# A change to a kernel

A Trainium2 kernel in raw Bass. Each change is traced through the code before it is run; then its result is given, and at the end why.

## The inputs

From the reference program:

~~~python
D_MODEL = 1024
BATCH = 1
SEQ = 256
DEPTH = 1
CONV_CH = D_MODEL
CONV_WIDTH = 31
N_HEADS = 16
HEAD_DIM = 64
ATTN_DIM = N_HEADS * HEAD_DIM
DILATION_GROUPS = ((128, 1), (512, 4), (2048, 16))
ATTN_BLOCK = 128
D_FF = 2816
FFN_CONV_WIDTH = 3
EPS = 1e-6
SPLITS = (2 * CONV_CH, 2 * CONV_CH + ATTN_DIM, 2 * CONV_CH + 2 * ATTN_DIM, 2 * CONV_CH + 3 * ATTN_DIM)
IN_COLS = 2 * CONV_CH + 3 * ATTN_DIM + 2 * D_MODEL
MLA_HEADS = 8
MLA_NOPE_DIM = 64
MLA_ROPE_DIM = 32
MLA_QK_DIM = MLA_NOPE_DIM + MLA_ROPE_DIM
MLA_V_DIM = 64
MLA_WIDTH = MLA_HEADS * MLA_V_DIM
MLA_Q_RANK = 384
MLA_KV_RANK = 256
ROPE_THETA = 10000.0
Q_BLOCK = 128
GLA_HEADS = 4
GLA_DV = D_MODEL // 2
GLA_DK = GLA_DV // 2
GLA_HEAD_K = GLA_DK // GLA_HEADS
GLA_HEAD_V = GLA_DV // GLA_HEADS
GLA_GATE_RANK = 16
GLA_GATE_TAU = 16.0
GLA_CHUNK = 64
D_FF_2 = -(-8 * D_MODEL // (3 * 256)) * 256
NORM_EPS = 1e-6
D_IN = sum(IN_SIZES)
_drawn_inputs = setup_inputs
def setup_inputs(seed=0):
    out = dict(first_inputs(seed))
    for name, value in second_inputs(seed + 1).items():
        if name != "x":
            out[name + "_2"] = value
    return out
def setup_inputs(seed=0):
    import zlib
    import numpy as np
    out = dict(_drawn_inputs(seed))
    spreads = {}
    factors = {'gate_b': 8.0,
     'conv_b': 2.963,
     'q_norm_g': 3.24,
     'k_norm_g': 2.852,
     'ffn_conv_b': 3.359,
     'ln_mix_2': 4.66,
     'mla_norm_cq_2': 8.0,
     'mla_norm_ckv_2': 8.0,
     'gla_b_gate_2': 5.179,
     'gla_norm_2': 8.0,
     'ln_ffn_2': 13.862,
     'final_norm_2': 8.072}
    for name, (base, spread) in spreads.items():
        noise = np.random.default_rng([zlib.crc32(name.encode()), seed]).standard_normal(out[name].shape)
        drawn = base * np.exp(spread * noise) if base else spread * noise
        out[name] = __import__('jax').numpy.asarray(drawn.astype(out[name].dtype))
    for name, factor in factors.items():
        out[name] = (out[name] * factor).astype(out[name].dtype)
    return out
~~~

## The kernel

This version passes the check below. Parts that the changes do not touch are left out, as marked.

~~~python
from contextlib import ExitStack
import numpy as np
import concourse.bass as bass
from concourse import mybir
F32 = mybir.dt.float32
F32R = mybir.dt.float32r
I32 = mybir.dt.int32
ALU = mybir.AluOpType
ACT = mybir.ActivationFunctionType
P = 128
S = 256
D = 1024
KD = D // P
FT = 22
# ... lines 15 to 35 left out
def stream_jobs():
# ... lines 37 to 49 left out
    for i in range(KD):
        add(("ao", i), "w_attn_out", rng(i * P), KD)
# ... lines 52 to 72 left out
        add(("qn", i), "mla_w_uq_2", rng(192 * i, 64) + rng(192 * i + 96, 64), 3)
    for i in range(2):
        add(("qr", i), "mla_w_uq_2", sum((rng(96 * (4 * i + h) + 64, 32) for h in range(4)), []), 3)
        add(("qrs", i), "mla_w_uq_2",
            sum((rng(96 * (4 * i + h) + 80, 16) + rng(96 * (4 * i + h) + 64, 16) for h in range(4)), []), 3)
    for i in range(4):
        add(("kn", i), "mla_w_ukv_2", rng(256 * i, 64) + rng(256 * i + 128, 64), 2)
    add(("mv", 0), "mla_w_ukv_2", sum((rng(128 * h + 64, 64) for h in range(MH)), []), 2)
    for i in range(4):
        add(("og", i), "w_in_2", rng(1712 + i * P), KD)
    for i in range(16):
        add(("g2", i), "w_in_2", rng(2224 + i * P), KD)
    for i in range(KD):
        add(("go", i), "gla_w_o_2", rng(i * P), 4)
    for i in range(KD):
        add(("mo", i), "mla_w_o_2", rng(i * P), 4)
    for i in range(KD):
        add(("wo2", i), "w_out_2", rng(i * P), KD)
    for i in range(FT):
        add(("fg", i), "ffn_w_gate_2", rng(i * P), KD)
        add(("fu", i), "ffn_w_up_2", rng(i * P), KD)
    for i in range(KD):
        add(("fd", i), "ffn_w_down_2", rng(i * P), FT)
    return jobs
def place_jobs():
    at, out = 0, []
    for key, name, cols, kt in stream_jobs():
        w = len(cols) // P
        at += -at % w
        out.append((key, name, cols, kt, at))
        at += kt * w
    return out, -(-at // CB)
VECS = [("norm1_g", 8), ("gate_b", 16), ("conv_b", 8), ("conv_norm_g", 8), ("qg", 1), ("kg", 1),
        ("norm2_g", 8), ("ffn_conv_b", 44), ("ln_mix_2", 8), ("mla_norm_cq_2", 3), ("mla_norm_ckv_2", 2),
        ("gla_b_gate_2", 2), ("gla_norm_2", 1), ("ln_ffn_2", 8), ("final_norm_2", 8),
        ("conv_w", 31 * 8), ("ffn_conv_w", 3 * 44), ("inv", 1), ("sgn", 1), ("eps", 1), ("one", 1), ("sel", P)]
def vec_at():
    at, out = 0, {}
    for n, w in VECS:
        out[n] = at
        at += w
    return out, at
BEHIND = (("uv", 1), ("ckv", 0), ("fu", 1))
def milestones():
    placed, _ = place_jobs()
    where, final = {}, {}
    for key, _, cols, kt, at in placed:
        w = len(cols) // P
        where[key] = (kt, at, w)
        for k in range(kt):
            final[(at + k * w) // CB] = (key, k)
    n, ends, used, blocks = 0, {}, {}, {}
    for key, (kt, at, w) in where.items():
        for k in range(kt):
            c = (at + k * w) // CB
            if final[c] == (key, k) or k == kt - 1 or key in BEHIND:
                n += 1
                blocks[key, k] = n
                if final[c] == (key, k):
                    used[c] = n
        ends[key] = n
    return where, ends, used, blocks
CONV_V = (0, 2, 3, 5, 7)
CONV_G = (1, 4, 6)
CONV_END = 56
def conv_plan():
    beside = [{}, {}]
    done = []
    chains = [[], []]
    owed = [0.0, 0.0]
    def some(n, side, count, c):
        out = beside[n].setdefault(c, [])
        was = len(out)
        while count > 0 and chains[n]:
            for ch in chains[n][:side]:
                out.append((ch[0], ch[1]))
                ch[1] += 1
                if ch[1] == 31:
                    chains[n].remove(ch)
                    done.append((ch[0], c))
                count -= 1
        return len(out) - was
# ... lines 155 to 161 stand in the diff
            chains[i in CONV_G].append([i, 0])
    for n, side in enumerate((2, 1)):
        some(n, side, 1000, CONV_END + 1)
    return beside[0], beside[1], done
NORMS = {"n1": (8, 0, 0), "cs": (8, 1, 0), "n2": (8, 0, 1), "mix": (8, 1, 0), "cq": (3, 0, 1), "ckv": (2, 1, 0),
         "ffn": (8, 0, 0), "fin": (8, 1, 1)}
SQ_AT = {"cq": 0, "ckv": 2}
NT_AT = {"cq": 3, "ckv": 0}
def norm_counts():
    steps = {"sq": lambda k, n: n, "add": lambda k, n: max(n - 2, 0), "sum": lambda k, n: 1, "rms": lambda k, n: 1,
             "nt": lambda k, n: n * (k not in ("cs", "fin")), "nhi": lambda k, n: n * (k not in ("cs", "fin")),
             "nlv": lambda k, n: (n + 1) // 2 * (k not in ("cs", "fin")),
             "nlg": lambda k, n: n // 2 * (k not in ("cs", "fin")),
             "xgh": lambda k, n: n * (k in ("n2", "mix", "ffn")), "xgl": lambda k, n: n * (k in ("n2", "mix", "ffn"))}
    out = {}
    for what, step in steps.items():
        total, out[what] = 0, {}
        for k, (n, _, _) in NORMS.items():
            out[what][k] = total
            total += step(k, n)
    return out
def sq_slot(inst, i):
    return SQ_AT.get(inst, 0) + (0 if inst == "ckv" else (i - 1) % NSQ)
def nt_slot(inst, i):
    return (NT_AT.get(inst, 0) + i) % NSQ
GLA_AFTER = {("qn", 2): 1, ("qrs", 0): 2, ("kn", 1): 3, ("mv", 0): 4, ("og", 0): 5, ("og", 1): 6, ("og", 2): 7,
             ("og", 3): 8, ("g2", 0): 9, ("g2", 1): 10, ("g2", 2): 11, ("g2", 3): 12, ("g2", 4): 13, ("g2", 5): 14,
             ("g2", 6): 15}
def attention_fills(heads, jobs):
    left, out = list(jobs), []
    for n in range(heads + 5):
        many = 1 + (len(left) > heads + 5 - n)
        out.append(left[:many])
        left = left[many:]
    return out
def two_blocks(nc, ws, x, vecs, pos, w_gate2, tabs, masks, out):
    V, NV = vec_at()
    _, n_chunks = place_jobs()
    WHERE, ENDS, USED, BLOCKS = milestones()
    TAPS_V, TAPS_G, CONV_DONE = conv_plan()
    CONV_ORDER = [i for i, _ in CONV_DONE]
    def first_chunk(key):
        return WHERE[key][1] // CB
    def last_chunk(key):
        kt, at, w = WHERE[key]
        return (at + kt * w - 1) // CB
    def ahead(c):
        return min(2 if c == 0 else c + AHEAD, n_chunks - 1)
    with ExitStack() as st:
        def sem(name):
            return st.enter_context(nc.semaphore(name))
        def sb(c, name, shape, dt=F32):
            return c.enter_context(nc.sbuf_tensor(name, shape, dt))
        px = [st.enter_context(nc.psum_tensor(f"px{i}", [P, 512], F32)) for i in range(8)]
        raw = sb(st, "raw", [P, NRAW, CW])
        whi = sb(st, "whi", [P, NSL, CW], F32R)
        wlo = sb(st, "wlo", [P, NSL, CW], F32R)
        X = sb(st, "X", [P, KD, S])
        hx = sb(st, "hx", [P, KD, 2, S], F32R)
        vc = sb(st, "vc", [P, NV])
        hb = sb(st, "hb", [P, 16])
        cw5 = sb(st, "cw5", [P, 31 * 8])
        qg8 = sb(st, "qg8", [P, 1])
        cg5 = sb(st, "cg5", [P, 8])
        ones = sb(st, "ones", [P, P])
        bd = sb(st, "bd", [P, P])
        ident = sb(st, "ident", [P, P])
        rope = sb(st, "rope", [P, 4, S])
        wg2 = sb(st, "wg2", [80, S])
        caus = sb(st, "caus", [P, S])
        rst = sb(st, "rst", [P, 2, 512])
        sq = sb(st, "sq", [P, NSQ, S])
        sqa = sb(st, "sqa", [P, 2, S])
        with ExitStack() as c:
            Q = sb(c, "Q", [P, KD, S])
            K = sb(c, "K", [P, KD, S])
            VT = sb(c, "VT", [P, 2, D])
            GA = sb(c, "GA", [P, KD, S])
            GB = sb(c, "GB", [P, KD, S])
            CI = sb(c, "CI", [P, KD, S + 30])
# ... lines 242 to 303 left out
        HX, AX, FX, AX2 = pairs(hx, KD), pairs(ax, KD), pairs(fx, FT), pairs(ax2, 4)
# ... lines 305 to 340 left out
        ACC = {i: px[3][:, S * (n % 2):S * (n % 2) + S] for n, i in enumerate(CONV_V)}
        TAP = {}
        for s_, plan in ((s_tapv, TAPS_V), (s_tapg, TAPS_G)):
            n = 0
            for c in sorted(plan):
                for i, j in plan[c]:
                    n += s_ is s_tapv or j > 0
                    TAP[i, j] = (s_, n)
# ... lines 349 to 371 left out
        def _(e):
            uses, turn, seen = [0] * 8, {}, [-1]
            JOBS, SMALL, VALUES, LINEAR = (0, 1, 2, 3), (4, 5, 6), (7,), (4, 5, 6, 7)
            FEW = (0, 1, 2)
# ... lines 376 to 384 left out
            def job(key, xs, ready=None, rings=None):
                kt, at_, w = WHERE[key]
                rings = rings or (JOBS, JOBS)
                banks = [take((key, t), rings[t]) for t in range(1 if w == 1 else 2)]
                for k in range(kt):
                    if ready:
                        ready(k)
                    c, o = (at_ + k * w) // CB, (at_ + k * w) % CB * P
                    if c != seen[0]:
                        seen[0] = c
                        e.wait_ge(*LOW[c])
                    H, L = whi[:, c % NSL, o:o + w * P], wlo[:, c % NSL, o:o + w * P]
                    xh, xl = xs[k]
                    first, end = k == 0, k == kt - 1
                    if w == 1:
                        b = banks[0]
                        e.matmul(b[:, 0:S], H, xh, start=first, stop=False)
                        e.matmul(b[:, 0:S], H, xl, start=False, stop=False)
                        m = e.matmul(b[:, 0:S], L, xh, start=False, stop=end)
                    else:
                        for t in range(2):
                            b, ts = banks[t], slice(t * P, t * P + P)
                            e.matmul(b[:, :], xh[:, ts], H, start=first, stop=False)
                            e.matmul(b[:, :], xh[:, ts], L, start=False, stop=False)
                            m = e.matmul(b[:, :], xl[:, ts], H, start=False, stop=end)
                    if (key, k) in BLOCKS:
                        m.then_inc(s_mm, 1)
            def sums(inst, ring=SMALL):
                n, half, _ = NORMS[inst]
                b = take(("sum", inst), ring)
                e.wait_ge(s_con, 1)
                if n > 2:
                    e.wait_ge(s_add, FROM["add"][inst] + n - 2)
                else:
                    e.wait_ge(s_sq, FROM["sq"][inst] + 1)
                e.matmul(b[:, 0:S], ones[:, :], sqa[:, half, :], start=True, stop=False, skip_group_check=True)
                e.wait_ge(s_sq, FROM["sq"][inst] + n)
                e.matmul(b[:, 0:S], ones[:, :], sq[:, sq_slot(inst, n - 1), :], start=False, stop=True,
                         skip_group_check=True).then_inc(s_sum, 1)
            def normed(inst):
                def ready(k):
                    if k % 2:
                        e.wait_ge(s_nlg, FROM["nlg"][inst] + k // 2 + 1)
                    else:
                        e.wait_ge(s_nlv, FROM["nlv"][inst] + k // 2 + 1)
                return ready
            def scores(a, h, parts):
                b = take(("sc", a, h), SMALL)
                n = 2 * len(parts)
                i = 0
                for q_, k_ in parts:
                    for o_, x_, y_ in ((b[:, 0:S], q_[:, P:S], k_[:, 0:S]), (b[:, S:S + P], q_[:, 0:P], k_[:, 0:P])):
                        i += 1
                        m = e.matmul(o_, x_, y_, start=(i == 1), stop=(i >= n - 1), skip_group_check=True)
                m.then_inc(s_sc[a], 1)
            def turn_probs(a, h, sP_):
                j = h % 3
                b = take(("tr", a, h), SMALL)
                e.wait_ge(s_nrm[a], h + 1)
                e.wait_ge(s_con, 6)
                e.transpose(b[:, 0:P], sP_[:, j, S:384], ident[:, :])
                e.transpose(b[:, P:S], sP_[:, j, 0:P], ident[:, :])
                e.transpose(b[:, S:384], sP_[:, j, P:S], ident[:, :]).then_inc(s_tr[a], 1)
            pair = {}
            def values(a, h, vt, sT_):
                j, o = h % 2, 64 * (h % 2)
                if h % 2 == 0:
                    pair[0] = take(("pv", a, h // 2), VALUES)
                b = pair[0]
                e.wait_ge(*BANK["tr", a, h])
                e.matmul(b[o:o + 64, 0:S], vt[:, 0, 64 * h:64 * h + 64], sT_[:, j, 0:S], start=True, stop=False,
                         skip_group_check=True)
                e.matmul(b[o:o + 64, P:S], vt[:, 1, 64 * h:64 * h + 64], sT_[:, j, S:384], start=False, stop=True,
                         skip_group_check=True).then_inc(s_pv[a], 1)
            def head_sums(m):
                b = take(("hs", m), SMALL)
                e.wait_ge(s_hsq, m + 1)
                e.wait_ge(s_con, 5)
                e.matmul(b[:, 0:S], bd[:, :], hsq[:, m % 3, :], start=True, stop=True).then_inc(s_hsum, 1)
            sums("n1")
            for i in range(KD):
                job(("ag", i), HX, normed("n1") if i == 0 else None, rings=(FEW,))
                job(("av", i), HX, rings=(FEW,))
            for n in range(2):
                job(("v", n), HX, rings=(FEW, SMALL))
            def qkg(m):
                job(QKG[m], HX, rings=(FEW,))
                if 0 <= m - 2 < 16:
                    head_sums(m - 2)
            for m in range(10):
                qkg(m)
            for n in range(NH + 5):
                if n < NH:
                    o, j = 64 * (n % 2), n // 2
                    e.wait_ge(s_hsc, 2 * j + 2)
                    if n == 0:
                        for key in (("v", 0), ("v", 1)):
                            for t in range(2):
                                e.wait_ge(*BANK[key, t])
                    scores(0, n, [(Q[o:o + 64, j, :], K[o:o + 64, j, :])])
                for m in FILL1[n]:
                    qkg(m)
                if 0 <= n - 5 < NH:
                    values(0, n - 5, VT, sT)
                if 0 <= n - 4 < NH:
                    turn_probs(0, n - 4, sP)
            def heads_out(k):
                e.wait_ge(*BANK["pv", 0, k])
            e.wait_ge(*TAP[CONV_V[-1], 30])
            for i in range(KD):
                job(("ao", i), AX, heads_out if i == 0 else None)
                if i == 2:
                    sums("cs")
            def conv_out(k):
                e.wait_ge(s_clo, k + 1)
            for i in range(KD):
                job(("co", i), HX, conv_out if i == 0 else None)
            def mixed(k):
                e.wait_ge(s_mixh[0], k + 1)
                e.wait_ge(s_mixl[0], k + 1)
            for i in range(KD):
                job(("wo", i), AX, mixed if i == 0 else None)
            def gained(inst):
                def ready(k):
                    e.wait_ge(s_xgl, FROM["xgl"][inst] + k + 1)
                return ready
            def ffn(f):
                kg, ku, kdn, inst, _, _, after, _ = FFNS[f]
                job((kg, 0), HX, gained(inst))
                sums(inst)
                job((ku, 0), HX)
                job((kg, 1), HX)
                job((ku, 1), HX)
                for i in range(2, FT):
                    job((kg, i), HX, normed(inst) if i == 2 else None)
                    job((ku, i), HX)
                def gated(k):
                    if k < FT - 2:
                        e.wait_ge(s_flg[f], k + 1)
                    else:
                        e.wait_ge(s_flv[f], k - FT + 3)
                for i in range(KD):
                    job((kdn, i), FX, gated if i == 0 else None)
            ffn(0)
            job(("cq", 0), HX, gained("mix"))
            sums("mix")
            job(("cq", 1), HX)
            job(("cq", 2), HX)
            job(("ckv", 0), HX)
            job(("ckv", 1), HX, normed("mix"))
            sums("cq")
            job(("kr", 0), HX)
            sums("ckv")
            job(("gq", 0), HX)
            b = take("dl", SMALL)
            e.wait_ge(s_glr, 1)
            e.wait_ge(s_wg2, 16)
            e.matmul(b[:, 0:S], wg2[64:80, 0:P], glr[64:80, :], start=True, stop=True, skip_group_check=True)
            e.matmul(b[:, S:2 * S], wg2[64:80, P:2 * P], glr[64:80, :], start=False, stop=True,
                     skip_group_check=True).then_inc(s_dl, 1)
            b = take("rk", SMALL)
            e.wait_ge(*BANK[("kr", 0), 0])
            e.matmul(b[:, 0:S], vc[0:64, V["sel"]:V["sel"] + P], glr[0:64, :], start=True, stop=True).then_inc(s_rk, 1)
            for key in (("gq", 1), ("gk", 0), ("gk", 1), ("gv", 0)):
                job(key, HX)
            def products(n):
                if n == 0:
                    q_, k_ = gq, gk
                else:
                    q_, k_ = QL[n % 2], KL[n % 2]
                bs = [take(("pr", n, par), LINEAR) for par in range(2)]
                if n == 0:
                    for key in (("gq", 0), ("gq", 1), ("gk", 0), ("gk", 1)):
                        e.wait_ge(*BANK[key, 0])
                else:
                    e.wait_ge(s_ql, n)
                    e.wait_ge(s_kl, n)
                for par in range(2):
                    o = 64 * par
                    for i in range(4):
                        p_, t = i // 2, i % 2
                        m = e.matmul(bs[par][:, i * P:i * P + P], k_[o:o + 64, p_, t * P:t * P + P],
                                     q_[o:o + 64, p_, t * P:t * P + P], start=(i == 0), stop=True, skip_group_check=True)
                m.then_inc(s_pr, 1)
            def turn_keys():
                b = take("tk", LINEAR)
                e.wait_ge(s_dk, 1)
                for t in range(2):
                    for p_ in range(2):
                        m = e.transpose(b[:, t * S + p_ * P:t * S + p_ * P + P], KL[1][:, p_, t * P:t * P + P], ident[:, :])
                m.then_inc(s_tk, 1)
            def chunk_sums():
                bs = [take(("cu", ci), LINEAR) for ci in range(3)]
                e.wait_ge(*BANK["tk"])
# ... lines 579 to 627 left out
            for i in range(4):
                job(("qn", i), CX[0:3], ready if i == 0 else None)
                linear(("qn", i))
            for i in range(2):
                job(("qr", i), CX[0:3])
                job(("qrs", i), CX[0:3])
                linear(("qrs", i))
            ready = normed("ckv")
            for i in range(4):
                job(("kn", i), CX[3:5], ready if i == 0 else None)
                linear(("kn", i))
            job(("mv", 0), CX[3:5])
            linear(("mv", 0))
            for i in range(4):
                job(("og", i), HX)
                linear(("og", i))
            def late(key):
# ... lines 645 to 647 left out
                job(key, CX[0:4] if key[0] == "go" else HX)
# ... lines 649 to 672 left out
            for i in range(KD):
                job(("mo", i), AX2, heads2_out if i == 0 else None)
# ... lines 675 to 677 left out
            for i in range(KD):
                job(("wo2", i), MX, mixed2 if i == 0 else None)
# ... lines 680 to 682 left out
        def _(e):
# ... lines 684 to 734 left out
            def products(c):
                for i, j in TAPS_G.get(c, ()):
# ... lines 737 to 742 left out
                    else:
                        if j > 4:
                            e.wait_ge(*TAP[i, j - 4])
                        elif i != CONV_G[0]:
                            e.wait_ge(*TAP[CONV_G[CONV_G.index(i) - 1], 30])
# ... lines 748 to 751 left out
            def conv_square(c):
                for n, i in conv_squares.get(c, ()):
                    e.wait_ge(*TAP[i, 30])
# ... lines 755 to 837 left out
            for i in range(KD):
                beside(("ao", i))
# ... lines 840 to 845 left out
                elif i == 2:
                    conv_square(CONV_END + 2)
                    e.wait_ge(*TAP[CONV_ORDER[-1], 30])
# ... lines 849 to 862 left out
            for i in range(KD):
                beside(("co", i))
                split_high(0, i, GA, ax[:, i, 0, :], ENDS["ao", 7])
# ... lines 866 to 1090 left out
        def _(e):
# ... lines 1092 to 1139 left out
            def taps(c):
                for i, j in TAPS_V.get(c, ()):
                    a, w = CI[:, i, j:j + S], cw5[:, j * 8 + i:j * 8 + i + 1]
                    if j == 0:
# ... lines 1144 to 1146 left out
                        if i in CONV_V[2:]:
                            e.wait_ge(*TAP[CONV_V[CONV_V.index(i) - 2], 30])
                        e.tensor_scalar(ACC[i], a, w, vec("conv_b", i), ALU.mult, ALU.add).then_inc(s_tapv, 1)
                    else:
                        e.wait_ge(*TAP[i, j - 1])
# ... lines 1152 to 1218 left out
            for i in range(KD):
                beside(("ao", i))
# ... lines 1221 to 1226 left out
                e.wait_ge(s_mm, ENDS["ao", i])
                e.wait_ge(*BANK[("g", 8 + i), 0])
                e.scalar_tensor_tensor(out=GB[:, i, :], in0=GB[:, i, :], scalar=1.0, in1=px_of[("ao", i), 0][:, 0:S],
                                       op0=ALU.add, op1=ALU.mult).then_inc(BANK[("ao", i), 0][0], 1)
# ... lines 1231 to 1246 left out
            for i in range(KD):
                beside(("co", i))
                e.wait_ge(*BANK[("g", i), 0])
                mix(0, ("co", i), i, GA, GB, ("ao", i))
# ... lines 1251 to 1549 left out
        def _(e):
# ... lines 1551 to 1590 left out
            def taps(c):
                for i, j in TAPS_G.get(c, ()):
                    if j:
                        e.wait_ge(s_prod, PROD[i, j])
                        if j > 1:
                            e.wait_ge(*TAP[i, j - 1])
# ... lines 1597 to 1626 left out
            beside(("ao", 0))
# ... lines 1628 to 1632 left out
            for i in range(1, KD):
                beside(("ao", i))
# ... lines 1635 to 1640 left out
            for i in range(KD):
                split_low(0, i, GA, ax[:, i, 1, :], ax[:, i, 0, :], ENDS["ao", 7])
# ... lines 1643 to 1807 left out
~~~

## The check

Each version is built for the chip and then run in the instruction-level simulator with its race detector on. The run must end, and the outputs must be finite and agree with the reference within bounds. A version can fail by a data race, a semaphore race, a deadlock, NaN or inf, wrong values, a read of memory that it has not written, or a refusal by the build. The simulator fills memory that was never written with NaN and refuses most reads of bytes that still belong to an earlier tile.

## Change 1, to the kernel above

~~~diff
--- before.py
+++ after.py
@@ -155,7 +155,8 @@
     for c in range(CONV_END + 1):
         quota = (2.8, 2.0 if c < 24 else 1.7)
         for n, side in enumerate((2, 1)):
-            owed[n] += quota[n]
+            if chains[n]:
+                owed[n] += quota[n]
             owed[n] -= some(n, side, int(owed[n]), c)
         if c < 16 and c % 2:
             i = c // 2
~~~

### Trace

1. One hunk, in `conv_plan`. `owed[n] += quota[n]` now runs only when `chains[n]` is non-empty. It alters `beside[0]`, `beside[1]` (TAPS_V, TAPS_G), `done` (CONV_DONE, CONV_ORDER), and through them the TAP values on s_tapv, `conv_squares`, and the chunk beside which each tap on CI and on ACC (px[3]) is issued. No shape, buffer or instruction is added.

2. Chains are appended after the taps of chunk c, at odd c < 16, with i = c // 2. Vector list: 0 at c=1, 2 at c=5, 3 at c=7, 5 at c=11, 7 at c=15. GpSimd list: 1 at c=3, 4 at c=9, 6 at c=13.

3. Old vector plan: owed is 2.8 at c=0 and 5.6 at c=1 with no chain. At c=2 owed is 8.4, giving taps (0,0..7). New plan: owed stays 0 through c=1; c=2 gives 2.8, two taps; c=3 gives 3.6, three taps; c=4 3.4, three; c=5 3.2, three. From c=6 two chains run, and `some` emits pairs, so owed can overshoot by one and is repaid. The list stays non-empty until all is done, so the plan lags by 5.6 taps throughout.

4. Vector totals: 5 × 31 = 155 taps. Old credit is 2.8(c+1), which reaches 155 near c=55, inside CONV_END = 56. New credit at c=56 is 55 × 2.8 = 154. About one tap is left, and `some(n, side, 1000, CONV_END + 1)` places it at chunk 57. The last chain is channel 7, since it joins only when a front place frees.

5. GpSimd totals: 3 × 31 = 93. Old credit: 24 × 2.0 = 48 by c=23, then 1.7 each; 45 more needs 27 chunks, so it ends at c=50, with channel 6 last. New credit: c=4..23 gives 40, c=24..56 gives 33 × 1.7 = 56.1, total 96.1. 53 more needs 32 chunks (54.4), so channel 6 ends at c=55. Nothing is left for chunk 57 on this side.

6. Completion chunks. GpSimd: channel 1 moves from c=15 (32) to c=19; channel 4 from c=32 (48+15.3) to c=36 (40+22.1); channel 6 from 50 to 55. Vector: chain 0 had about 16 taps at c=5 and now has 11; the pair then gives 1.4 each, so it ends near c=20 instead of c=16. The later ones shift by two to four chunks. Channel 7 ends at 56 or 57. CONV_ORDER still ends 6, 7, though the early order of 0 and 1 may swap.

7. Do the semaphore values follow the plan? TAP is rebuilt by `for c in sorted(plan): for i, j in plan[c]`, which includes key 57, so `TAP[CONV_V[-1], 30]` exists and equals 155 as before. The value is reached only if the vector stream calls `taps(57)`. The lines that call `taps` and define `beside` are left out. The flush at `CONV_END + 1` and the call `conv_square(CONV_END + 2)` show the streams are laid out for entries past 56.

8. Does px[3] get reused too early? PE uses `rings=(FEW,)` (banks 0-2), SMALL and VALUES during the conv phase, and `e.wait_ge(*TAP[CONV_V[-1], 30])` stands before the first ("ao", i) job on JOBS, which includes bank 3. A later last tap delays that wait without weakening it.

9. ACC halves: a new chain starts with `e.wait_ge(*TAP[CONV_V[CONV_V.index(i) - 2], 30])`. With side=2 a third chain starts only after one of the front two is removed. Chain 0 leads 2 by 11 taps, and each later chain trails its partner, so chains end in order 0, 2, 3, 5, 7 and the awaited tap 30 is always issued earlier in the same stream. No self-wait arises. Within a chain `e.wait_ge(*TAP[i, j - 1])` holds.

10. GpSimd chains: products wait `TAP[i, j - 4]` or the previous channel's tap 30; the adds wait `s_prod >= PROD[i, j]`. Both engines walk the same TAPS_G by chunk, one chain at a time, so each wait names something earlier in plan order. Bursts are smaller than the old first burst of 10 at c=4.

11. Is CI[:, i] read before it is written? The first tap of channels 0 and 1 stays at c=2 and c=4; all others start at the same chunk or later. The waits at j == 0 are left out; later issue cannot undercut them.

12. Squares: `conv_square` waits `TAP[i, 30]` keyed from CONV_DONE; channel 6 done at 55 must fall on a called chunk. The construction of `conv_squares` is left out. The final item is guarded by `e.wait_ge(*TAP[CONV_ORDER[-1], 30])`. A swap in order alters only the summation order.

13. No printed line shows a fault. The arithmetic per channel is unchanged and all waits are derived from the plan. The riskiest new access is the late vector tap (7,30) on px[3] near chunk 57, closed against PE by `e.wait_ge(*TAP[CONV_V[-1], 30])`. The residual risk is a deadlock from two completions crowding the last chunks in unprinted lines. The version should pass.

Verdict before the run: it passes the check (chance of passing: 80 in 100).

### Result

The version deadlocked.

~~~text
DeadlockException: Deadlock detected!
simulate(): machine quiescent with 7 timeline(s) still parked — deadlock:
  Core 0: PE waits for DVE, DVE waits for PE.
  Core 0: PE is stuck at I-1701 (EventSemaphore, just before kernel.py:402): s_tapv (Sem139) is 153 and must be >= 155. DVE I-10733 (TensorScalarPtr, kernel.py:1153) would add 1, but comes 2 instructions after I-10730, where DVE is stuck; 1 more instruction would add to it.
  Core 0: DVE is stuck at I-10730 (EventSemaphore, just before kernel.py:1230): s_mm (Sem118) is 56 and must be >= 57. PE I-1733 (Matmult, kernel.py:404) would add 1, but comes 25 instructions after I-1701, where PE is stuck; 261 more instructions would add to it.
  Core 0: ACT is stuck at I-8320 (Activation, kernel.py:693): s_mm (Sem118) is 56 and must be >= 57. PE I-1733 (Matmult, kernel.py:404) would add 1, but comes 25 instructions after I-1701, where PE is stuck; 261 more instructions would add to it.
  Core 0: PL is stuck at I-12783 (EventSemaphore, just before kernel.py:1580): s_sq (Sem129) is 14 and must be >= 15. ACT I-8322 (Activation, kernel.py:702) would add 1, but comes 1 instruction after I-8320, where ACT is stuck; 38 more instructions would add to it.
  Core 0: SP is stuck at I-13455 (DMACopy, kernel.py:1723): s_lov (Sem116) is 45 and must be >= 46. DVE I-10738 (TensorTensor, kernel.py:1103) would add 1, but comes 5 instructions after I-10730, where DVE is stuck; 205 more instructions would add to it.
~~~

## Trying a fix

PE waits for s_tapv 155, the `TAP[CONV_V[-1], 30]` wait before job ("ao", 0); the count is 153. DVE, which owes both increments, waits first for s_mm 57, which that job supplies. Step 4 left about one tap for chunk 57, and step 8 saw only a delay. The guard on `owed[n] += quota[n]` removes the credit of chunks 0 and 1: 55 × 2.8 = 154 by chunk 56. The message shows 153, consistent with `int(owed[n])` cutting a float sum just below 154. Two taps are flushed to `CONV_END + 1`. A repair can fit 155 taps before chunk 57; rates set for the shorter span do so and keep the guard. GpSimd lost 8 credits the same way, moving channel 6 from chunk 50 to 55.

~~~diff
--- before.py
+++ after.py
@@ -154,5 +154,5 @@
         return len(out) - was
     for c in range(CONV_END + 1):
-        quota = (2.8, 2.0 if c < 24 else 1.7)
+        quota = (2.9, 2.4 if c < 24 else 1.7)
         for n, side in enumerate((2, 1)):
             if chains[n]:
~~~

The vector credit is 53 × 2.9 = 153.7 at chunk 54 and 156.6 at 55, so channel 7 ends at 55, as before the change. GpSimd has 20 × 2.4 = 48 at chunk 23, the old total, so channel 6 ends at 50 again. By this count the completion order is 1, 0, 2, 4, 3, 5, 6, 7, also the old one. Early completions still move a few chunks; left-out square waits are a small risk. Chance of passing: 90 in 100.

The patched version passed the check.

The run confirms that raising the rates clears the deadlock; it was not run on a chip. The patch cures the fault: by count every tap now falls before chunk 57, and the guard on `owed[n]` stays. It gives up the old vector rate, and the old GpSimd rate before chunk 24; the GpSimd rate of 1.7 from chunk 24 on is unchanged. The need for the new GpSimd rate is unproven. Fitting all 155 taps before chunk 57 is one repair, not the only one: issuing the last taps ahead of DVE's wait for the job would also break the cycle.

## Why change 1 failed

The rule comes from the code and the message: a waiting engine cannot issue increments that stand later in its own stream. PE's wait on the last vector tap precedes the first ("ao", i) job, so that tap has to stand in the DVE stream ahead of DVE's wait for the job.

Before the change, credit of 2.8(c+1) reached 156.8 at c=55. The vector side of the flush was therefore empty, and that protected these lines.

A chip would hang too, since the cycle is fixed by program order. The Trainium skill, "Debugging Trainium Hangs", lists unsatisfiable semaphore waits as a cause of hangs.

The trace in hindsight. Step 8 went wrong: "A later last tap delays that wait without weakening it." It tested only the reuse of px[3], not whether DVE could still issue the tap.

Step 7 took the flush to show that "the streams are laid out for entries past 56". It asked whether `taps(57)` is called, not where. The printed DVE loop has `beside(("ao", i))` followed by `e.wait_ge(s_mm, ENDS["ao", i])`. The call `conv_square(CONV_END + 2)` under `i == 2` of an ao loop suggests that chunk 57 falls before i=2, behind DVE's wait for job ("ao", 0). The lines that call `taps` are left out, so this placement was an inference, but an available one.

Step 4's "About one tap is left" should be two. Step 6's "The later ones shift by two to four chunks" is false for channels 2 and 5, which end at c=27 and c=49 in both plans, before and after change 1. Step 13 named as its safeguard the wait that deadlocks.

The patched version keeps that wait where it is and ends channel 7 at c=55, so the flush is empty again.

To carry over. When a schedule change pushes work into a previously empty overflow slot, find where the producing engine issues that slot. Then check that it does not stand behind a wait for work that the consumer issues only after waiting for the slot's last increment.
